# A change to a kernel

A Trainium2 kernel in Tile for eight cores. Each change is traced through the code before it is run; then its result is given, and at the end why.

## The inputs

From the reference program:

~~~python
D_MODEL = 1024
BATCH = 1
SEQ = 512
DEPTH = 2
N_GROUPS = 4
GROUP_WIDTH = D_MODEL // N_GROUPS
D_MIX = N_GROUPS * GROUP_WIDTH
HEAD_DIM = 64
N_HEADS_G = GROUP_WIDTH // HEAD_DIM
RWKV_LORA = 32
RWKV_DECAY_SCALE = math.exp(-0.5)
RWKV_LNX_EPS = 64e-5
RWKV_IN = 3 * GROUP_WIDTH + 2 * RWKV_LORA
RWKV_COLS = RWKV_IN + GROUP_WIDTH
BRANCH_COLS = 4 * GROUP_WIDTH
W_IN_COLS = RWKV_COLS + 3 * BRANCH_COLS
CONV_WIDTH = 3
MOBA_BLOCK = 256
MOBA_TOPK = 3
MOBA_QBLOCK = 128
RET_CHUNK = 128
REL_BUCKETS = 32
REL_MAX_DIST = 128
NORM_EPS = 1e-6
kernel_name = "hymba_style_rwkv7_conv_moba_retnet_hybrid"
_drawn_inputs = setup_float32
def setup_float32(seed: int = 0) -> dict:
    key = jax.random.key(0)
    ks = jax.random.split(key, 17)
    f32 = jnp.float32
    nrm = lambda k, shape: jax.random.normal(k, shape, f32)
    G, L = GROUP_WIDTH, RWKV_LORA
    return {
        "x": nrm(ks[0], (BATCH, SEQ, D_MODEL)),
        "norm_w": 1.0 + 0.02 * nrm(ks[1], (DEPTH, D_MODEL)),
        "w_in": nrm(ks[2], (DEPTH, D_MODEL, W_IN_COLS)) * D_MODEL ** -0.5,
        "w_out": nrm(ks[3], (DEPTH, D_MIX, D_MODEL)) * D_MIX ** -0.5,
        "rwkv_mu": jax.random.uniform(ks[4], (DEPTH, RWKV_IN), f32),
        "rwkv_w0": 0.5 * nrm(ks[5], (DEPTH, G)),
        "rwkv_w2": nrm(ks[6], (DEPTH, L, G)) * 0.5 * L ** -0.5,
        "rwkv_a0": 0.5 * nrm(ks[7], (DEPTH, G)),
        "rwkv_a2": nrm(ks[8], (DEPTH, L, G)) * 0.5 * L ** -0.5,
        "rwkv_k_k": 0.85 + 0.05 * nrm(ks[9], (DEPTH, G)),
        "rwkv_k_a": 1.0 + 0.05 * nrm(ks[10], (DEPTH, G)),
        "rwkv_r_k": 0.1 * nrm(ks[11], (DEPTH, N_HEADS_G, HEAD_DIM)),
        "rwkv_lnx_w": 1.0 + 0.02 * nrm(ks[12], (DEPTH, G)),
        "rwkv_lnx_b": 0.02 * nrm(ks[13], (DEPTH, G)),
        "conv_w": nrm(ks[14], (DEPTH, CONV_WIDTH, G)) * CONV_WIDTH ** -0.5,
        "rel_bias": 0.5 * nrm(ks[15], (REL_BUCKETS, N_HEADS_G)),
        "final_norm_w": 1.0 + 0.02 * nrm(ks[16], (D_MODEL,)),
    }
def setup_float32(seed=0):
    import zlib
    import numpy as np
    out = dict(_drawn_inputs(seed))
    spreads = {}
    factors = {'rwkv_k_k': 8.0,
     'rwkv_lnx_w': 6.953,
     'rwkv_lnx_b': 6.882,
     'final_norm_w': 8.165,
     'rel_bias': 3.522}
    for name, (base, spread) in spreads.items():
        noise = np.random.default_rng([zlib.crc32(name.encode()), seed]).standard_normal(out[name].shape)
        drawn = base * np.exp(spread * noise) if base else spread * noise
        out[name] = __import__('jax').numpy.asarray(drawn.astype(out[name].dtype))
    for name, factor in factors.items():
        out[name] = (out[name] * factor).astype(out[name].dtype)
    return out
def setup_inputs():
    return {k: jnp.asarray(v).astype(jnp.bfloat16) for k, v in setup_float32(0).items()}
~~~

## The kernel

This version passes the check below. Parts that the changes do not touch are left out, as marked.

~~~python
import math
import ml_dtypes
import numpy as np
import concourse.bass as bass
from concourse import mybir
bf = mybir.dt.bfloat16
f32 = mybir.dt.float32
ACT = mybir.ActivationFunctionType
OP = mybir.AluOpType
GROUPS = [list(range(8))]
T, D, L = 512, 1024, 2
C = 64
DECAY = math.exp(-0.5)
NEG = -1.0e30
NP_ = 14
(MU_R, MU_K, MU_V, MU_L, W0, A0, K_K, K_A, R_K, LNW, LNB, CW0, CW1, CW2) = range(NP_)
def input_shard_spec():
    hd = ("core_b", "hbm")
    return {
        "x": (None, ("core_a", "core_b", "hbm"), None),
        "rwkv_w0": (None, hd),
        "rwkv_w2": (None, None, hd),
# ... lines 23 to 32 left out
def _bucket(d):
    d = np.asarray(d)
    df = np.maximum(d, 1).astype(np.float32)
    large = 16 + (np.log(df / np.float32(16)) / np.float32(math.log(8.0)) * np.float32(16)).astype(np.int32)
    large = np.minimum(large, 31)
    return np.where(d < 16, d, large)
def _pack(parts, rows=128):
    offs, arrs, o = {}, [], 0
    for k, v in parts.items():
        offs[k] = (o, v.shape[1])
        arrs.append(v)
        o += v.shape[1]
    return offs, np.concatenate(arrs, 1).astype(ml_dtypes.bfloat16)
def _consts():
    eye = np.eye(128, dtype=np.float32)
# ... lines 48 to 53 left out
    rw = {
# ... lines 55 to 58 left out
        "scanm": np.tile((np.arange(256) % 64 != 0).astype(np.float32), (128, 1)),
# ... lines 60 to 64 left out
    th = (1.0 / (10000.0 ** np.linspace(0.0, 1.0, 32, dtype=np.float32))).astype(np.float32)
    ang = (np.arange(T, dtype=np.float32)[:, None] * th[None, :]).astype(np.float32)
    cs = np.repeat(np.cos(ang.astype(np.float64)).T, 2, axis=0)
    sn = np.repeat(np.sin(ang.astype(np.float64)).T, 2, axis=0)
    at = {
        "flip": eye[::-1].copy(),
        "swp": swp,
        "cos": np.concatenate([np.ones((64, T)), cs], 0),
# ... lines 73 to 75 left out
    for m in range(639):
        dist = 511 - m
        if dist >= 0:
            oneh[int(_bucket(dist)), m] = 1.0
        else:
            oneh[32, m] = NEG
    return _pack(common), _pack(rw), _pack(at), oneh.astype(ml_dtypes.bfloat16)
def _decay_tables():
    out = np.zeros((4, 128, T), np.float32)
    s = np.arange(128)[:, None]
    t = np.arange(T)[None, :]
    for h in range(4):
        lg = math.log(1.0 - 2.0 ** (-5.0 - h))
        out[h] = np.where(t >= s, np.exp(lg * np.maximum(t - s, 0)), 0.0)
    return out.reshape(512, T).astype(ml_dtypes.bfloat16)
def kernel(tc, ins, outs):
    nc = tc.nc
    V, S, G, PE = nc.vector, nc.scalar, nc.gpsimd, nc.tensor
    pid = nc.partition_id()
    (co, carr), (ro, rarr), (ao, aarr), oarr = _consts()
    NT = max(rarr.shape[1], aarr.shape[1])
# ... lines 97 to 110 left out
    SYNC = mybir.DependencyInfo(mybir.DependencyClass.Sync, mybir.DependencyReason.DATA)
    with contextlib.ExitStack() as es:
        pool = es.enter_context(tc.sbuf_pool(name="glob", bufs=1))
        dpool = es.enter_context(tc.tile_pool(name="dr", bufs=1, space=bass.MemoryType.DRAM))
        def sb(shape, dt, name):
            return pool.tile(shape, dt, name=name)
        h64 = (pid % 4) * 64
        isat = pid // 4
        warmup = sb([128, 1], f32, "warmup")
        V.memset(warmup[:], 0.0)
        xs = sb([128, 512], bf, "xs")
        nc.sync.dma_start(out=xs[0:64, :], in_=ins["x"][0][:, 0:512])
        nc.scalar.dma_start(out=xs[64:128, :], in_=ins["x"][0][:, 512:1024])
        S.activation(warmup[:], warmup[:], ACT.Tanh)
        pairt = sb([128, 128], f32, "pairt")
        cst = sb([128, carr.shape[1]], bf, "cst")
        nc.gpsimd.dma_start(out=cst[:], in_=cdram[:, :])
        nws = [sb([128, 512], bf, f"nw{l}") for l in range(3)]
        def load_nw(l, eng):
            src = ins["norm_w"][l] if l < 2 else ins["final_norm_w"]
            src = src[0:D]
            src = bass.AP(tensor=src.tensor, offset=src.offset, ap=[[512, 2], [0, 64], [1, 512]])
            return [eng.dma_start(out=nws[l][:], in_=src)]
        nc.sync.dma_start(out=pairt[:], in_=pdram[:, :])
        load_nw(0, nc.sync)
        tcst = sb([128, NT], bf, "tcst")
        K = {k: cst[:, o:o + n] for k, (o, n) in co.items()}
        K.update({k: tcst[:, o:o + n] for k, (o, n) in list(ro.items()) + list(ao.items())})
        wts = [sb([128, 8, 9, 64], bf, f"wt{l}") for l in range(L)]
        wos = [sb([128, 8, 1024], bf, f"wo{l}") for l in range(L)]
        held = []
        def load_w(l, slots, eng, hold=False):
            wv = ins["w_in"][l].rearrange("(k p) c -> p k c", p=128)
            for q in slots:
                rwo = (0, None, 256, 1088, 512, 1344, 832, 1600, 1856)[q]
                ato = (2112, 3136, 2368, 3392, 2624, 3648, 2880, 3904, 2112)[q]
                if q == 1:
                    base = isat * (ato - 768) + isat * h64 + 768
                else:
                    base = h64 + isat * (ato - rwo) + rwo
                i = eng.dma_start(out=wts[l][:, :, q, :], in_=wv[:, :, bass.ds(base, 64)])
                if hold:
                    held.append(i)
        def load_wo(l):
            wov = ins["w_out"][l].rearrange("(a e c p) n -> e a p c n", a=2, e=2, c=4, p=64)
            for e in range(2):
                for a in range(2):
                    held.append(nc.sync.dma_start(out=wos[l][64 * e:64 * e + 64, 4 * a:4 * a + 4, :], in_=wov[e, a]))
        prow = sb([2, NP_, 64], bf, "prow")
        lw = sb([128, 2, 64], bf, "lw")
# ... lines 161 to 172 left out
        def late_params():
            held.append(nc.gpsimd.dma_start(out=oneh[:], in_=odram[:, :]))
            held.append(nc.gpsimd.dma_start(out=prow[:, 0:3, :], in_=ins["rwkv_mu"][:, 0:768].rearrange("l (i h) -> l i h", i=3)[:, :, bass.ds(h64, 64)]))
            for p, v in ((K_K, "rwkv_k_k"), (K_A, "rwkv_k_a"), (LNW, "rwkv_lnx_w"), (LNB, "rwkv_lnx_b")):
                held.append(nc.gpsimd.dma_start(out=prow[:, p, :], in_=ins[v][:, :]))
            held.append(nc.gpsimd.dma_start(out=prow[:, R_K, :], in_=ins["rwkv_r_k"][:, 0, :]))
            held.append(nc.gpsimd.dma_start(out=prow[:, CW0:CW0 + 3, :], in_=ins["conv_w"][:, :, :]))
            held.append(V.tensor_copy(lw[64:128, :, :], lw[0:64, :, :]))
        dect = sb([128, 512], bf, "dect")
        bv = sb([1, 640], bf, "bv")
        bdram = dpool.tile([1, 640], bf, name="bdram")
# ... lines 184 to 189 left out
        rblk = [sb([128, 128], bf, f"rblk{l}") for l in range(L)]
        psb0 = tc.psum_pool(name="psb0", bufs=1)
        psb = psb0.__enter__()
        NOSYNC = mybir.DependencyInfo(mybir.DependencyClass.NoSync, mybir.DependencyReason.DATA)
        def prm_cols(psum, lo, hi):
            pps = psum([128, hi - lo, 2], bf)
            for i in range(lo, hi):
                for th in range(2):
                    PE.transpose(pps[64 * th:64 * th + 64, i - lo, :], prow[:, i, :], K["eye"][0:2, 0:2])
            V.tensor_copy(prm[:, lo:hi, :], pps[:])
        def params(psum):
            prm_cols(psum, 0, A0 + 1)
            V.tensor_scalar(omu[:], prm[:, 0:4, :], -1.0, 1.0, OP.mult, OP.add)
            V.tensor_scalar(hwa[:], prm[:, W0:A0 + 1, :], 0.5, None, OP.mult)
        def params2(psum):
            prm_cols(psum, A0 + 1, NP_)
            V.tensor_scalar(hka[:, 0, :], prm[:, K_A, :], 0.5, None, OP.mult)
            V.tensor_scalar(hka[:, 1, :], prm[:, K_A, :], -0.5, 1.0, OP.mult, OP.add)
        def warm(psum, n, rhs=None, after=None):
            wps_ = psum([128, 256])
            if rhs is None:
                rhs = last_pl[0][:].rearrange("p b t -> p (b t)")
            for i in range(n):
                for d in range(2):
                    m = PE.matmul(wps_[64 * d:64 * d + 64, :], lhsT=K["eye"][:, 64 * d:64 * d + 64], rhs=rhs, start=True, stop=True)
                    if after is not None and i + d == 0:
                        tc.add_manual_dep(m.ins, after.ins.name, NOSYNC, reason="filler behind this")
        last_pl = [None]
        def bias_table(psum):
            for i, (a, b) in enumerate(((0, 512), (512, 640))):
                bps = psum([1, 512])
                PE.matmul(bps[:, 0:b - a], lhsT=rb[:], rhs=oneh[:, a:b], start=True, stop=True)
                S.copy(bv[:, a:b], bps[:, 0:b - a])
            nc.sync.dma_start(out=bdram[:], in_=bv[:])
            bsrc = bdram[0:1, 0:512]
            bsrc = bass.AP(tensor=bsrc.tensor, offset=bsrc.offset, ap=[[1, 128], [1, 512]])
            nc.sync.dma_start(out=btab[:], in_=bsrc)
        hT = [sb([128, 8, 4, 64], bf, f"hT{d}") for d in range(2)]
        ymine = sb([128, 512], bf, "ymine")
        yall = sb([128, 8, 64], bf, "yall")
        fin = [sb([128, 8, 256], bf, f"fin{d}") for d in range(2)]
        mhalf = sb([128, 4], f32, "mhalf")
        V.memset(mhalf[:], -0.5)
        QRI = sb([128, 4, 3, 64], bf, "QRI")
        ysq = sb([128, 4, 65], f32, "ysq")
        HPZ = sb([128, 4, 2, 64], f32, "HPZ")
        halo = sb([128, 4], f32, "halo")
        Pt = sb([128, 4, 65], f32, "Pt")
        rsb = sb([128, 512], f32, "rsb")
        qsc = sb([128, 2], f32, "qsc")
        def init_consts():
            V.memset(ysq[:, :, 64:65], 64e-5)
            V.memset(Pt[:, :, 0:1], 1.0)
            V.memset(halo[0:64, :], 0.0)
            V.memset(rsb[0:64, :], 1.0)
            V.memset(qsc[0:64, 0:1], 0.125)
            V.memset(qsc[64:128, 0:1], 1.0)
            V.memset(qsc[0:64, 1:2], 1.0)
            V.memset(qsc[64:128, 1:2], 0.125)
        def rstd(xin, name, psb, split=False):
            junk = pool.tile([128, 512], bf, name="junk", tag="junk")
            junk2 = pool.tile([128, 256], bf, name="junk2", tag="junk2")
            ss = pool.tile([128, 1], f32, name=f"ss{name}")
            nps = psb.tile([128, 1], f32, name="nps", tag="p0")
            if split:
                ss2 = pool.tile([128, 1], f32, name=f"ssb{name}")
                S.activation(junk[:, 0:256], xin[:, 0:256], ACT.Square, accum_out=ss[:])
                V.scalar_tensor_tensor(junk2[:], xin[:, 256:512], 1.0, xin[:, 256:512], OP.mult, OP.mult, accum_out=ss2[:])
                PE.matmul(nps[:], lhsT=pairt[:], rhs=ss2[:], start=True, stop=False)
            else:
                S.activation(junk[:], xin[:], ACT.Square, accum_out=ss[:])
            m = PE.matmul(nps[:], lhsT=pairt[:], rhs=ss[:], start=not split, stop=True)
            warm(lambda sh: psb.tile(sh, f32, name='wm', tag='p2'), 5, K["eye"].unsqueeze(1).broadcast_to([128, 2, 128]), m)
            rst = pool.tile([128, 1], f32, name=f"rst{name}")
            ms = pool.tile([128, 1], f32, name=f"ms{name}")
            V.tensor_scalar(ms[:], nps[:], 1e-6, None, OP.add)
            G.tensor_tensor(rst[:], ms[:], mhalf[:, 0:1], OP.pow)
            return rst
        def boundary(xin, nw, name, psb, split=False):
            rst = rstd(xin, name, psb, split)
            xnw = pool.tile([128, 512], bf, name="xnw", tag="xnw")
            V.tensor_tensor(xnw[:], xin[:], nw[:], OP.mult)
            rdg = pool.tile([128, 128], bf, name="rdg", tag="rdg")
            V.tensor_scalar(rdg[:], K["eye"], rst[:], None, OP.mult)
            tps = psb.tile([128, 4, 2, 64], f32, name="tps", tag="p1b")
            for b in range(4):
                m2 = PE.matmul(tps[:, b].rearrange("p d t -> p (d t)"), lhsT=xnw[:, 128 * b:128 * b + 128], rhs=rdg[:], start=True, stop=True)
            pls = []
            for d in range(2):
                pl = pool.tile([128, 4, 64], bf, name=f"pl{d}", tag=f"pl{d}")
                c = (S.copy if d == 0 else V.tensor_copy)(pl[:], tps[:, :, d, :])
                pls.append((pl, c))
            with tc.collective(replica_groups=GROUPS, shared_outs=[hT[0][:], hT[1][:]], sems=2) as cc:
                for d in range(2):
                    cc.remote_dma_broadcast_einops(
                        hT[d][:].rearrange("p r k t -> p r (k t)"), pls[d][0][:].rearrange("p b t -> p (b t)"),
                        remote_sem=cc.sems[d], repeat="R p f -> S p R f")
                for d in range(2):
                    cc.wait_inc(cc.sems[d], 16, acquire=[hT[d][:]])
            last_pl[0] = pls[0][0]
            if not split:
                warm(lambda sh: psb.tile(sh, f32, name="wm", tag="p2"), 8, xs[:, 0:256], m2)
            return pls[1][1]
        def hx(k, th):
            return hT[k // 4][:, 4 * th:4 * th + 4, k % 4, :]
        def rwkv(l):
            wt = wts[l]
            def P(i):
                return prm[:, i, l:l + 1]
            with contextlib.ExitStack() as e2:
                wp = e2.enter_context(tc.sbuf_pool(name=f"rw{l}", bufs=1))
                pp = e2.enter_context(tc.psum_pool(name=f"rp{l}", bufs=1))
                def w(name, shape=(128, 256), dt=bf):
                    return wp.tile(list(shape), dt, name=f"{name}_{l}")
                cnt = [0, 0]
                def ps(shape, dt=f32):
                    cnt[0] += 1
                    return pp.tile(shape, dt, name=f"ps{cnt[0]}_{l}", tag=f"b{cnt[0] % ring[0]}")
                ring = [6]
                def side(shape, dt=f32):
                    cnt[1] += 1
                    return pp.tile(shape, dt, name=f"sd{cnt[1]}_{l}", tag=f"s{cnt[1] % 2}")
                TH = (slice(0, 64), slice(64, 128))
                def proj(wfn, half, p):
                    for k in range(4 * half, 4 * half + 4):
                        for th in range(2):
                            PE.matmul(p[TH[th]], lhsT=wfn(k), rhs=hx(k, th), start=k == 0, stop=k == 7)
                def side_half(q, half, p):
                    proj(lambda k: wt[:, k, q, :], half, p)
                def mix(p, mi, out):
                    t1 = wp.tile([128, 256], f32, name=f"mx{mi}_{l}")
                    S.activation(t1[:], p[:], ACT.Copy, scale=omu[:, mi, l:l + 1])
                    V.tensor_copy(halo[64:128, mi:mi + 1], p[0:64, 255:256])
                    V.scalar_tensor_tensor(out[:, 1:256], p[:, 0:255], P(mi), t1[:, 1:256], OP.mult, OP.add)
                    V.scalar_tensor_tensor(out[:, 0:1], halo[:, mi:mi + 1], P(mi), t1[:, 0:1], OP.mult, OP.add)
                def v3(t):
                    return t[:].rearrange("p (c t) -> p c t", c=4)
                def dmm(out, lh, rh, start=True, stop=True, cs_=range(4)):
                    for c in cs_:
                        for th in range(2):
                            PE.matmul(out(TH[th], c), lhsT=lh(TH[th], c), rhs=rh(TH[th], c), start=start, stop=stop)
                mask4 = K["mask"].rearrange("p (a t) -> p a t", a=2).unsqueeze(1).broadcast_to([128, 4, 2, 64])
                maskl4 = K["maskl"].unsqueeze(1).broadcast_to([128, 4, 64])
                eye4 = K["eye64"].unsqueeze(1).broadcast_to([128, 4, 64])
                ey = K["eye"]
                if l == 0:
                    G.tensor_copy(QRI[:, :, 2, :], eye4)
                    G.memset(HPZ[:], 0.0)
                warm(ps, 6)
                man = tc.manual_schedule(engines={mybir.EngineType.PE, mybir.EngineType.Activation, mybir.EngineType.DVE, mybir.EngineType.Pool})
                man.__enter__()
                wfs = [lambda k: wt[:, k, 1, :], lambda k: wt[:, k, 2, :], lambda k: wt[:, k, 0, :], lambda k: wt[:, k, 4, :]]
                lo, pk, pr, pv = [ps([128, 256]) for _ in range(4)]
                for f, p in zip(wfs, (lo, pk, pr, pv)):
# ... lines 344 to 418 left out
                tg, pgc = w("tg"), w("pgc")
                cc_ = w("cc", (128, 258))
                cu = w("cu", (128, 258))
                side_half(6, 0, pg)
                side_half(6, 1, pg)
                side_half(7, 0, ph)
                S.copy(pbs[:], pb)
                S.copy(cc_[:, 2:258], pc)
                S.activation(tg[:], pg, ACT.Tanh, scale=0.5)
                n1p = ps([128, 4, 64])
                dmm(lambda s, c: n1p[s, c], lambda s, c: QRI[s, c, 0, :], lambda s, c: nB[s, c])
                N1 = w("N1", (128, 4, 64))
                V.tensor_tensor(N1[:], n1p[:], maskl4, OP.mult)
                MK = w("MK", (128, 4, 2, 64))
                kps = ps([128, 4, 2, 64])
                dmm(lambda s, c: kps[s, c], lambda s, c: Kt[s, c], lambda s, c: QRI[s, c, 0:2, :])
                V.tensor_tensor(MK[:], kps[:], mask4, OP.mult)
                tq = ps([128, 4, 64], bf)
# ... lines 437 to 439 left out
                X0 = w("X0", (128, 4, 2, 64))
                S.copy(X0[:, :, 0, :], tq[:])
                ntp = ps([128, 4, 64], bf)
                for c in range(4):
                    for th in range(2):
                        PE.transpose(ntp[TH[th], c, :], N1[TH[th], c, :], ey[TH[th], 64 * th:64 * th + 64])
                NT = w("NT", (128, 4, 64))
                S.copy(NT[:], ntp[:])
                Vt = w("Vt", (128, 4, 64))
                tv = ps([128, 4, 64])
                vm3 = v3(vm)
                for c in range(4):
                    for th in range(2):
                        PE.matmul(tv[TH[th], c, :], lhsT=vm3[TH[th], c, :], rhs=K["vcen"][TH[th], :], start=True, stop=True)
                S.copy(Vt[:], tv[:])
                Ktok = w("Ktok", (128, 4, 64))
                MB = w("MB", (128, 4, 2, 64))
                def tok_major(dst, src):
                    t_ = ps([128, 4, 64], bf)
                    for c in range(4):
                        for th in range(2):
                            PE.transpose(t_[TH[th], c, :], src[TH[th], c, :], ey[TH[th], 64 * th:64 * th + 64])
                    S.copy(dst, t_[:])
                def arb():
                    ab_ = ps([128, 4, 64])
                    dmm(lambda s, c: ab_[s, c], lambda s, c: nB[s, c], lambda s, c: QRI[s, c, 1, :])
                    V.tensor_tensor(MB[:, :, 0, :], ab_[:], mask4[:, :, 1, :], OP.mult)
                xprev = [X0[:, 0:2]]
                xa = lambda s, c: X0[s, c]
                def square(lev, Pn, PT_):
                    q1 = ps([128, 4, 64])
                    dmm(lambda s, c: q1[s, c], lambda s, c: Pn[s, c, :], lambda s, c: PT_[s, c, :])
                    P1 = w(f"P1{lev}", (128, 4, 64))
                    V.tensor_copy(P1[:], q1[:])
                    P0 = None
                    if lev < 4:
                        q0 = ps([128, 4, 64])
                        dmm(lambda s, c: q0[s, c], lambda s, c: PT_[s, c, :], lambda s, c: Pn[s, c, :])
                        P0 = w(f"P0{lev}", (128, 4, 64))
                        S.copy(P0[:], q0[:])
                    return P0, P1
                def apply(lev, xacc, PT_):
                    xpa, xpb = ps([128, 2, 2, 64]), ps([128, 2, 2, 64])
                    na, nb = w(f"Xa{lev}", (128, 2, 2, 64)), w(f"Xb{lev}", (128, 2, 2, 64))
                    for c in range(4):
                        for th in range(2):
# ... lines 486 to 488 left out
                            if c >= 2:
                                PE.matmul(o, lhsT=ey[s, 64 * th:64 * th + 64], rhs=xacc(s, c), start=False, stop=True)
                    V.tensor_tensor(na[:], xpa[:], xprev[0], OP.add)
                    S.copy(nb[:], xpb[:])
                    xprev[0] = na[:]
                    return lambda s, c: (na, nb)[c // 2][s, c % 2]
                Pn, PT_ = N1, NT
                Pq = square(0, Pn, PT_)
                av = ps([128, 4, 64])
                dmm(lambda s, c: av[s, c], lambda s, c: MK[s, c, 0, :], lambda s, c: Vt[s, c, :])
                S.copy(X0[:, :, 1, :], av[:])
                side_half(7, 1, ph)
                rk, gs = w("rk"), w("gs")
# ... lines 502 to 504 left out
                for lev in range(5):
                    nxt = square(lev + 1, *Pq) if lev < 4 else None
                    xa = apply(lev, xa, PT_)
                    PT_ = Pq[1]
                    Pq = nxt
                    if lev == 0:
                        tok_major(Ktok[:], Kt)
                        tok_major(MB[:, :, 1, :], nB)
                        V.tensor_scalar(rblk[l][:], K["blk"], P(R_K), None, OP.mult)
                        S.copy(pgc[:], pg)
                    if lev == 1:
                        arb()
                        S.activation(tg[:], tg[:], ACT.Copy, bias=1.0)
                        S.copy(cu[:, 2:258], ph)
                        G.tensor_tensor(gs[:], tg[:], pgc[:], OP.mult)
                        G.tensor_scalar(gl[:], gs[:], P(LNW), 0.5, OP.mult, OP.mult)
# ... lines 521 to 523 left out
                    if lev >= 1 and lev < 4:
                        V.tensor_scalar(cdg[l][:, lev - 1, :], K["eye"], P(CW0 + lev - 1), None, OP.mult)
                    if lev == 2:
                        pcg_ = side([128, 2, 256])
                        pcg, bo = pcg_[:, 0], pcg_[:, 1]
                        side_half(8, 0, pcg)
                    if lev == 3:
                        side_half(8, 1, pcg)
                        S.activation(tcg[:], pcg, ACT.Tanh, scale=0.5)
                xa = apply(5, xa, PT_)
                def ZW(s, c, a):
                    return xa(s, c)[:, a, :]
                gfa, gfb = ps([128, 2, 2, 64]), ps([128, 2, 2, 64])
                FGa = w("FGa", (128, 2, 2, 64))
                FGb = w("FGb", (128, 2, 2, 64))
                SG = w("SG", (128, 4, 2, 64))
                def gfmm(c):
                    for th in range(2):
                        s = TH[th]
                        o = (gfa, gfb)[c // 2][s, c % 2]
                        PE.matmul(o, lhsT=ZW(s, c, 0), rhs=MB[s, c, :, :], start=True, stop=c < 2)
                        if c >= 2:
                            PE.matmul(o, lhsT=ey[s, 64 * th:64 * th + 64], rhs=QRI[s, c, 1:3, :], start=False, stop=True)
                gfmm(0)
                gfmm(1)
                hp = ps([128, 4, 64])
                for c in range(4):
                    for th in range(2):
                        s = TH[th]
                        PE.matmul(hp[s, c], lhsT=Ktok[s, c, :], rhs=Vt[s, c, :], start=True, stop=False)
                        PE.matmul(hp[s, c], lhsT=MB[s, c, 1, :], rhs=ZW(s, c, 1), start=False, stop=True)
                gfmm(2)
                gfmm(3)
                V.tensor_tensor(FGa[:], gfa[:], QRI[:, 0:2, 1:3, :], OP.add)
                V.tensor_tensor(HPZ[:, :, 0, :], hp[:], Pt[:, :, 64:65].broadcast_to([128, 4, 64]), OP.mult)
                S.copy(FGb[:], gfb[:])
                def FG(s, c, a):
                    return (FGa, FGb)[c // 2][s, c % 2, a, :]
                g0 = ps([128, 64])
                for th in range(2):
# ... lines 564 to 570 left out
                S.activation(c3[:], cvp[:], ACT.Copy, scale=0.5)
                S.copy(pcs[:], pcg)
                S.activation(tcg[:], tcg[:], ACT.Copy, bias=1.0)
                G.tensor_tensor(c3[:], c3[:], pbs[:], OP.mult)
                G.tensor_tensor(pcs[:], pcs[:], tcg[:], OP.mult)
                yT = pp.tile([128, 4, 64], f32, name=f"yT_{l}", tag="b4")
                yp = pp.tile([128, 4, 64], f32, name=f"yp_{l}", tag="b5")
                ring[0] = 4
                def yterm(n, th, c):
                    s = TH[th]
                    first = c == 0 and n == 0
                    last = n == (1 if th == 0 and c == 0 else 2)
                    a, b = ((lambda: (MK[s, c, 1, :], Vt[s, c, :])), (lambda: (MB[s, c, 0, :], ZW(s, c, 1))), (lambda: (FG(s, c, 0), Sx(th, c))))[n]()
                    PE.matmul(yp[s, c], lhsT=a, rhs=b, start=first, stop=last, skip_group_check=True)
                    PE.matmul(yT[s, c], lhsT=b, rhs=a, start=first, stop=last, skip_group_check=True)
                H1 = TH[1]
                S1 = w("S1", (128, 4, 64))
                def Sx(th, c):
                    return SG[TH[0], c, 0, :] if th == 0 else S1[TH[1], c, :]
                for j in (1, 2):
                    sp = ps([128, 2, 64])
# ... lines 592 to 594 left out
                    if j == 1:
# ... lines 596 to 598 left out
                        for th in range(2):
                            G.tensor_tensor(ymine[64:128, 256 * th:256 * th + 256], c3[TH[th], :], pcs[TH[th], :], OP.mult)
                    for c in range(4):
                        for th in range(2):
# ... lines 603 to 609 left out
                GT = w("GT", (128, 3, 64))
                S.copy(GT[H1], gt[H1])
                for c in range(1, 4):
                    yterm(2, 0, c)
                sa = ps([128, 3, 64])
                for j in range(3):
                    PE.matmul(sa[H1, j, :], lhsT=GT[H1, j, :], rhs=S1[H1, 0, :], start=True, stop=True)
                V.tensor_tensor(S1[H1, 1:4, :], sa[H1], SG[H1, 1:4, 0, :], OP.add)
                warm(ps, 2, SG[:, 2:4].rearrange("p c a t -> p (c a t)"))
                for c in range(4):
                    yterm(2, 1, c)
                S.activation(ysq[:, :, 0:64], yp[:], ACT.Square, scale=0.125)
                st = w("st", (128, 4), f32)
                V.tensor_reduce(st[:], ysq[:], mybir.AxisListType.X, OP.add)
                yr = w("yr", (128, 4))
                G.tensor_tensor(yr[:], st[:], mhalf[:], OP.pow)
                warm(ps, 8, SG[:, 2:4].rearrange("p c a t -> p (c a t)"))
                yg = w("yg", dt=f32)
                V.tensor_tensor(yg[:], yT[:].rearrange("p c t -> p (c t)"), gl[:], OP.mult)
                rbp = ps([128, 256])
                for c in range(4):
                    for th in range(2):
                        PE.matmul(rbp[TH[th], 64 * c:64 * c + 64], lhsT=yr[TH[th], c:c + 1].broadcast_to([64, 64]), rhs=ey[TH[th], 64 * th:64 * th + 64], start=True, stop=True)
                y1 = w("y1")
                V.tensor_tensor(y1[:], yg[:], rbp[:], OP.mult)
                for th in range(2):
                    V.tensor_tensor(ymine[0:64, 256 * th:256 * th + 256], y1[TH[th], :], bg[TH[th], :], OP.add)
                warm(ps, 10, yr[:].unsqueeze(2).broadcast_to([128, 4, 64]))
                man.__exit__(None, None, None)
        def attn(l):
            wt = wts[l]
            with contextlib.ExitStack() as e2:
                wp = e2.enter_context(tc.sbuf_pool(name=f"at{l}", bufs=1))
                pp = e2.enter_context(tc.psum_pool(name=f"ap{l}", bufs=1))
                def w(name, shape=(128, 512), dt=bf):
                    return wp.tile(list(shape), dt, name=f"{name}_{l}")
                cnt = [0]
                ring = [0]
                def ps(shape, dt=f32):
                    cnt[0] += 1
                    return pp.tile(shape, dt, name=f"as{cnt[0]}_{l}", tag=f"b{cnt[0] % 7}")
                U = slice(64, 128)
                man = tc.manual_schedule(engines={mybir.EngineType.PE, mybir.EngineType.Activation, mybir.EngineType.DVE, mybir.EngineType.Pool})
                man.__enter__()
                warm(ps, 6)
                hall = lambda k: hT[k // 4][:, :, k % 4, :]
                def proj_half(p, q, half):
                    for k in range(4 * half, 4 * half + 4):
                        PE.matmul(p[:], lhsT=wt[:, k, 2 * q:2 * q + 2, :].rearrange("p a b -> p (a b)"), rhs=hall(k), start=k == 0, stop=k == 7)
                pq, pk = ps([128, 512]), ps([128, 512])
                proj_half(pq, 0, 0)
                proj_half(pk, 1, 0)
                proj_half(pq, 0, 1)
                proj_half(pk, 1, 1)
                if l == 0:
# ... lines 665 to 668 left out
                def rot_a(r, name):
                    sp = ps([128, 512])
                    PE.matmul(sp[U, :], lhsT=K["swp"][U, 64:128], rhs=r[U, :], start=True, stop=True)
                    t1, t2 = w(name + "1"), w(name + "2")
                    G.tensor_tensor(t1[U, :], r[U, :], K["cos"][U, :], OP.mult)
                    V.tensor_tensor(t2[U, :], sp[U, :], K["sin"][U, :], OP.mult)
                    return t1, t2
                def rot_b(t, name):
                    ro = w(name + "3")
                    V.tensor_tensor(ro[U, :], t[0][U, :], t[1][U, :], OP.add)
                    return ro
                pvt = ps([128, 4, 128])
                def vproj(tt):
                    for k in range(8):
                        for e in range(2):
                            PE.matmul(pvt[64 * e:64 * e + 64, tt, :], lhsT=hT[k // 4][:, 2 * tt + e, k % 4, :], rhs=wt[:, k, 4:6, :], start=k == 0, stop=k == 7)
                scs, mxs, exs, ens = {}, {}, {}, {}
                PT = w("PT", (128, 4, 512))
                def score(i):
                    n = 128 * (i + 1)
                    sc = ps([128, 512])
                    PE.matmul(sc[:, 0:n], lhsT=K["flip"], rhs=btab[:, 512 - n:512], start=True, stop=False)
                    PE.matmul(sc[:, 0:n], lhsT=qr[0:64, 128 * i:128 * i + 128], rhs=kr[0:64, 0:n], start=False, stop=True)
                    scs[i] = sc
                def soft(i):
                    n = 128 * (i + 1)
                    mx = w(f"mx{i}", (128, 1), f32)
                    V.tensor_reduce(mx[:], scs[i][:, 0:n], mybir.AxisListType.X, OP.max, negate=True)
                    ex = w(f"ex{i}", (128, n))
                    sm = w(f"sm{i}", (128, 1), f32)
                    S.activation(ex[:], scs[i][:, 0:n], ACT.Exp, bias=mx[:], accum_out=sm[:])
                    exs[i] = (ex, sm)
                def normp(i):
                    n = 128 * (i + 1)
                    ex, sm = exs[i]
                    rc = w(f"rc{i}", (128, 1), f32)
                    V.reciprocal(rc[:], sm[:])
                    en = w(f"en{i}", (128, n))
                    V.tensor_scalar(en[:], ex[:], rc[:], None, OP.mult)
                    ens[i] = en
                def trans(i):
                    tp = ps([128, 4, 128], bf)
                    for kb in range(i + 1):
                        PE.transpose(tp[:, kb, :], ens[i][:, 128 * kb:128 * kb + 128], K["eye"])
                    (V.tensor_copy if i % 2 == 0 else S.copy)(PT[:, 0:i + 1, 128 * i:128 * i + 128], tp[:, 0:i + 1, :])
                tq_ = rot_a(qr, "rq")
                vproj(0)
# ... lines 716 to 725 left out
                vt = w("vt", (128, 4, 128))
                S.copy(vt[:], pvt[:])
                RT = w("RT", (128, 4, 512))
                for kb in range(4):
# ... lines 730 to 741 left out
                po = pp.tile([128, 512], f32, name=f"po_{l}", tag="b7")
# ... lines 743 to 752 left out
                rv = w("rv", (128, 4), f32)
                V.tensor_scalar(rv[:], vp[:], 1.0 / 64, 1e-6, OP.mult, OP.add)
                rr = w("rr", (128, 4))
                G.tensor_tensor(rr[:], rv[:], mhalf[:], OP.pow)
                normp(1)
                normp(0)
                trans(1)
                trans(0)
                tg = w("tg")
                S.activation(tg[:], pg[:], ACT.Tanh, scale=0.5)
                gs = w("gs")
                V.scalar_tensor_tensor(gs[:], tg[:], 1.0, pg[:], OP.add, OP.mult)
                for kb in range(4):
                    PE.matmul(po[0:64, 128 * kb:512], lhsT=vt[:, kb, 0:64], rhs=PT[:, kb, 128 * kb:512], start=kb == 0, stop=kb == 3)
                rbp = ps([128, 512])
                for i in range(4):
                    PE.matmul(rbp[U, 128 * i:128 * i + 128], lhsT=rr[:, i:i + 1].broadcast_to([128, 64]), rhs=K["eye"], start=True, stop=True)
                S.copy(rsb[U, :], rbp[U, :])
                y1 = w("y1")
                V.tensor_tensor(y1[:], po[:], rsb[:], OP.mult)
                V.scalar_tensor_tensor(ymine[:], y1[:], 0.5, gs[:], OP.mult, OP.mult)
                warm(ps, 24, PT[:, 0, 256:512])
                man.__exit__(None, None, None)
        init_consts()
        plc = boundary(xs, nws[0], "0", psb, split=True)
        late_params()
        load_w(0, [3, 5], nc.sync, hold=True)
        held.append(nc.sync.dma_start(out=tcst[:, NT1:NT], in_=tdram[bass.ds(isat * 128, 128), NT1:NT]))
        load_w(0, [6, 7, 8], nc.sync, hold=True)
        held.append(nc.sync.dma_start(out=dect[:], in_=ddram[bass.ds((pid % 4) * 128, 128), :]))
        held.extend(load_nw(1, nc.sync))
        load_wo(0)
        load_w(1, [1, 2, 0, 4, 3, 5, 6, 7, 8], nc.sync, hold=True)
        held.extend(load_nw(2, nc.sync))
        load_wo(1)
        for i in held:
            tc.add_manual_dep(i.ins, plc.ins.name, SYNC, reason="after the first exchange starts")
        psb0.__exit__(None, None, None)
        xadd = [xs]
        for l in range(L):
            with tc.If(pid >= 4 if l == 0 else pid < 4) as cmp:
                (attn, rwkv)[l](l)
            with cmp.Else():
                (rwkv, attn)[l](l)
            with tc.collective(replica_groups=GROUPS, shared_outs=[yall[:]], sems=1) as cc:
                (recv,) = cc.sems
                cc.remote_dma_broadcast_einops(yall[:], ymine[:], remote_sem=recv, rearrange="R p (S t) -> S p R t")
                cc.wait_inc(recv, 16, acquire=[yall[:]])
            psbc = tc.psum_pool(name=f"psb{l + 1}", bufs=1)
            psb = psbc.__enter__()
            ops_ = psb.tile([128, 512], f32, name="ops", tag="p1")
            for n, xa in enumerate(xadd):
                for d in range(2):
                    PE.matmul(ops_[64 * d:64 * d + 64, :], lhsT=K["eye"][:, 64 * d:64 * d + 64], rhs=xa[:], start=n == 0, stop=False)
            for r in range(8):
                for d in range(2):
                    m = PE.matmul(ops_[64 * d:64 * d + 64, :], lhsT=yall[:, r, :], rhs=wos[l][:, r, 512 * d:512 * d + 512], start=False, stop=r == 7)
            warm(lambda sh: psb.tile(sh, f32, name="wm", tag="p2"), 2, xs[:, 0:256], m)
            if l == 0:
                boundary(ops_, nws[1], "1", psb)
                xhi = sb([128, 512], bf, "xhi")
                S.copy(xhi[:], ops_[:])
                xlo = sb([128, 512], bf, "xlo")
                V.tensor_tensor(xlo[:], ops_[:], xhi[:], OP.subtract)
                xadd = [xhi, xlo]
            else:
                rst = rstd(ops_, "2", psb)
                hn = []
                for d in range(2):
                    h = sb([128, 256], bf, f"hn{d}")
                    V.scalar_tensor_tensor(h[:], ops_[:, 256 * d:256 * d + 256], rst[:], nws[2][:, 256 * d:256 * d + 256], OP.mult, OP.mult)
                    hn.append(h)
            psbc.__exit__(None, None, None)
        with tc.collective(replica_groups=GROUPS, shared_outs=[fin[0][:], fin[1][:]], sems=2) as cc:
            for d in range(2):
                cc.remote_dma_broadcast_einops(fin[d][:], hn[d][:], remote_sem=cc.sems[d], repeat="R p f -> S p R f")
            for d in range(2):
                cc.wait_inc(cc.sems[d], 16, acquire=[fin[d][:]])
        ov = outs[0][0].rearrange("(r t) (d e f) -> e d t r f", r=8, d=2, e=2)
        for e in range(2):
            for d in range(2):
                (nc.sync if d else nc.scalar).dma_start(out=ov[e, d], in_=fin[e][64 * d:64 * d + 64, :, :])
~~~

## The check

Each version is built for the chip and then run in the instruction-level simulator with its race detector on. The run must end, and the outputs must be finite and agree with the reference within bounds. A version can fail by a data race, a semaphore race, a deadlock, NaN or inf, wrong values, a read of memory that it has not written, or a refusal by the build. The simulator fills memory that was never written with NaN and refuses most reads of bytes that still belong to an earlier tile. Tile gives a tile its slot at its first write; tiles of one tag take their slots in the order in which the code first writes them, while other ready work may be reordered; a deadlock over slots is found when the kernel is built.

## Change 1, to the kernel above

~~~diff
--- before.py
+++ after.py
@@ -224,9 +224,9 @@
             bsrc = bdram[0:1, 0:512]
             bsrc = bass.AP(tensor=bsrc.tensor, offset=bsrc.offset, ap=[[1, 128], [1, 512]])
             nc.sync.dma_start(out=btab[:], in_=bsrc)
-        hT = [sb([128, 8, 4, 64], bf, f"hT{d}") for d in range(2)]
+        hTs = [[sb([128, 8, 4, 64], bf, f"hT{l}{d}") for d in range(2)] for l in range(L)]
         ymine = sb([128, 512], bf, "ymine")
-        yall = sb([128, 8, 64], bf, "yall")
+        yalls = [sb([128, 8, 64], bf, f"yall{l}") for l in range(L)]
         fin = [sb([128, 8, 256], bf, f"fin{d}") for d in range(2)]
         mhalf = sb([128, 4], f32, "mhalf")
         V.memset(mhalf[:], -0.5)
@@ -265,7 +265,7 @@
             V.tensor_scalar(ms[:], nps[:], 1e-6, None, OP.add)
             G.tensor_tensor(rst[:], ms[:], mhalf[:, 0:1], OP.pow)
             return rst
-        def boundary(xin, nw, name, psb, split=False):
+        def boundary(xin, nw, name, psb, cc, sems, hT, split=False):
             rst = rstd(xin, name, psb, split)
             xnw = pool.tile([128, 512], bf, name="xnw", tag="xnw")
             V.tensor_tensor(xnw[:], xin[:], nw[:], OP.mult)
@@ -276,24 +276,24 @@
                 m2 = PE.matmul(tps[:, b].rearrange("p d t -> p (d t)"), lhsT=xnw[:, 128 * b:128 * b + 128], rhs=rdg[:], start=True, stop=True)
             pls = []
             for d in range(2):
-                pl = pool.tile([128, 4, 64], bf, name=f"pl{d}", tag=f"pl{d}")
+                pl = pool.tile([128, 4, 64], bf, name=f"pl{d}{name}")
                 c = (S.copy if d == 0 else V.tensor_copy)(pl[:], tps[:, :, d, :])
                 pls.append((pl, c))
-            with tc.collective(replica_groups=GROUPS, shared_outs=[hT[0][:], hT[1][:]], sems=2) as cc:
-                for d in range(2):
-                    cc.remote_dma_broadcast_einops(
-                        hT[d][:].rearrange("p r k t -> p r (k t)"), pls[d][0][:].rearrange("p b t -> p (b t)"),
-                        remote_sem=cc.sems[d], repeat="R p f -> S p R f")
-                for d in range(2):
-                    cc.wait_inc(cc.sems[d], 16, acquire=[hT[d][:]])
+            for d in range(2):
+                cc.remote_dma_broadcast_einops(
+                    hT[d][:].rearrange("p r k t -> p r (k t)"), pls[d][0][:].rearrange("p b t -> p (b t)"),
+                    remote_sem=sems[d], repeat="R p f -> S p R f")
+            for d in range(2):
+                cc.wait_inc(sems[d], 16, acquire=[hT[d][:]])
             last_pl[0] = pls[0][0]
             if not split:
                 warm(lambda sh: psb.tile(sh, f32, name="wm", tag="p2"), 8, xs[:, 0:256], m2)
             return pls[1][1]
-        def hx(k, th):
-            return hT[k // 4][:, 4 * th:4 * th + 4, k % 4, :]
         def rwkv(l):
+            hT = hTs[l]
             wt = wts[l]
+            def hx(k, th):
+                return hT[k // 4][:, 4 * th:4 * th + 4, k % 4, :]
             def P(i):
                 return prm[:, i, l:l + 1]
             with contextlib.ExitStack() as e2:
@@ -637,6 +637,7 @@
                 warm(ps, 10, yr[:].unsqueeze(2).broadcast_to([128, 4, 64]))
                 man.__exit__(None, None, None)
         def attn(l):
+            hT = hTs[l]
             wt = wts[l]
             with contextlib.ExitStack() as e2:
                 wp = e2.enter_context(tc.sbuf_pool(name=f"at{l}", bufs=1))
@@ -774,7 +775,8 @@
                 warm(ps, 24, PT[:, 0, 256:512])
                 man.__exit__(None, None, None)
         init_consts()
-        plc = boundary(xs, nws[0], "0", psb, split=True)
+        with tc.collective(replica_groups=GROUPS, shared_outs=[hTs[0][0][:], hTs[0][1][:]], sems=2) as cc:
+            plc = boundary(xs, nws[0], "0", psb, cc, cc.sems, hTs[0], split=True)
         late_params()
         load_w(0, [3, 5], nc.sync, hold=True)
         held.append(nc.sync.dma_start(out=tcst[:, NT1:NT], in_=tdram[bass.ds(isat * 128, 128), NT1:NT]))
@@ -788,46 +790,47 @@
         for i in held:
             tc.add_manual_dep(i.ins, plc.ins.name, SYNC, reason="after the first exchange starts")
         psb0.__exit__(None, None, None)
-        xadd = [xs]
-        for l in range(L):
-            with tc.If(pid >= 4 if l == 0 else pid < 4) as cmp:
-                (attn, rwkv)[l](l)
+        plf = last_pl[0]
+        def layers(mixer, cc):
+            xadd = [xs]
+            an = mixer.__name__
+            last_pl[0] = plf
+            for l in range(L):
+                mixer(l)
+                yall = yalls[l]
+                cc.remote_dma_broadcast_einops(yall[:], ymine[:], remote_sem=cc.sems[l], rearrange="R p (S t) -> S p R t")
+                cc.wait_inc(cc.sems[l], 16, acquire=[yall[:]])
+                psbc = tc.psum_pool(name=f"psb{l + 1}{an}", bufs=1)
+                psb = psbc.__enter__()
+                ops_ = psb.tile([128, 512], f32, name="ops", tag="p1")
+                for n, xa in enumerate(xadd):
+                    for d in range(2):
+                        PE.matmul(ops_[64 * d:64 * d + 64, :], lhsT=K["eye"][:, 64 * d:64 * d + 64], rhs=xa[:], start=n == 0, stop=False)
+                for r in range(8):
+                    for d in range(2):
+                        m = PE.matmul(ops_[64 * d:64 * d + 64, :], lhsT=yall[:, r, :], rhs=wos[l][:, r, 512 * d:512 * d + 512], start=False, stop=r == 7)
+                warm(lambda sh: psb.tile(sh, f32, name="wm", tag="p2"), 2, xs[:, 0:256], m)
+                if l == 0:
+                    boundary(ops_, nws[1], f"1{an}", psb, cc, cc.sems[2:4], hTs[1])
+                    xhi = sb([128, 512], bf, f"xhi{an}")
+                    S.copy(xhi[:], ops_[:])
+                    xlo = sb([128, 512], bf, f"xlo{an}")
+                    V.tensor_tensor(xlo[:], ops_[:], xhi[:], OP.subtract)
+                    xadd = [xhi, xlo]
+                else:
+                    rst = rstd(ops_, f"2{an}", psb)
+                    for d in range(2):
+                        h = sb([128, 256], bf, f"hn{d}{an}")
+                        V.scalar_tensor_tensor(h[:], ops_[:, 256 * d:256 * d + 256], rst[:], nws[2][:, 256 * d:256 * d + 256], OP.mult, OP.mult)
+                        cc.remote_dma_broadcast_einops(fin[d][:], h[:], remote_sem=cc.sems[4 + d], repeat="R p f -> S p R f")
+                    for d in range(2):
+                        cc.wait_inc(cc.sems[4 + d], 16, acquire=[fin[d][:]])
+                psbc.__exit__(None, None, None)
+        with tc.collective(replica_groups=GROUPS, shared_outs=[yalls[0][:], yalls[1][:], hTs[1][0][:], hTs[1][1][:], fin[0][:], fin[1][:]], sems=6) as cc:
+            with tc.If(pid >= 4) as cmp:
+                layers(attn, cc)
             with cmp.Else():
-                (rwkv, attn)[l](l)
-            with tc.collective(replica_groups=GROUPS, shared_outs=[yall[:]], sems=1) as cc:
-                (recv,) = cc.sems
-                cc.remote_dma_broadcast_einops(yall[:], ymine[:], remote_sem=recv, rearrange="R p (S t) -> S p R t")
-                cc.wait_inc(recv, 16, acquire=[yall[:]])
-            psbc = tc.psum_pool(name=f"psb{l + 1}", bufs=1)
-            psb = psbc.__enter__()
-            ops_ = psb.tile([128, 512], f32, name="ops", tag="p1")
-            for n, xa in enumerate(xadd):
-                for d in range(2):
-                    PE.matmul(ops_[64 * d:64 * d + 64, :], lhsT=K["eye"][:, 64 * d:64 * d + 64], rhs=xa[:], start=n == 0, stop=False)
-            for r in range(8):
-                for d in range(2):
-                    m = PE.matmul(ops_[64 * d:64 * d + 64, :], lhsT=yall[:, r, :], rhs=wos[l][:, r, 512 * d:512 * d + 512], start=False, stop=r == 7)
-            warm(lambda sh: psb.tile(sh, f32, name="wm", tag="p2"), 2, xs[:, 0:256], m)
-            if l == 0:
-                boundary(ops_, nws[1], "1", psb)
-                xhi = sb([128, 512], bf, "xhi")
-                S.copy(xhi[:], ops_[:])
-                xlo = sb([128, 512], bf, "xlo")
-                V.tensor_tensor(xlo[:], ops_[:], xhi[:], OP.subtract)
-                xadd = [xhi, xlo]
-            else:
-                rst = rstd(ops_, "2", psb)
-                hn = []
-                for d in range(2):
-                    h = sb([128, 256], bf, f"hn{d}")
-                    V.scalar_tensor_tensor(h[:], ops_[:, 256 * d:256 * d + 256], rst[:], nws[2][:, 256 * d:256 * d + 256], OP.mult, OP.mult)
-                    hn.append(h)
-            psbc.__exit__(None, None, None)
-        with tc.collective(replica_groups=GROUPS, shared_outs=[fin[0][:], fin[1][:]], sems=2) as cc:
-            for d in range(2):
-                cc.remote_dma_broadcast_einops(fin[d][:], hn[d][:], remote_sem=cc.sems[d], repeat="R p f -> S p R f")
-            for d in range(2):
-                cc.wait_inc(cc.sems[d], 16, acquire=[fin[d][:]])
+                layers(rwkv, cc)
         ov = outs[0][0].rearrange("(r t) (d e f) -> e d t r f", r=8, d=2, e=2)
         for e in range(2):
             for d in range(2):
~~~

### Trace

1. Hunks in order.
 - `hT` becomes `hTs[l][d]` (four tiles of 4096 B per partition) and `yall` becomes `yalls[l]` (two of 1024 B).
 - `boundary` takes `cc, sems, hT`. Its `pl` tiles lose the tags `pl0`/`pl1` and get names containing `name`. Its own collective goes.
 - `hx` moves into `rwkv`; `rwkv` and `attn` bind `hT = hTs[l]`.
 - The first boundary is wrapped in a two-semaphore collective.
 - The layer loop becomes `layers(mixer, cc)`, traced once in an If and once in its Else, inside one collective with six semaphores. The mixer exchange, second boundary, output matmuls, final norm and final exchange now sit in the branches. New names carry `an`.

2. Does each core still run the same mixers? At l=0 the old code used `pid >= 4` for attn, else rwkv. At l=1, `pid < 4` took `(attn, rwkv)[1]`, rwkv, else attn. So cores 4 to 7 ran attn twice and cores 0 to 3 rwkv twice. `with tc.If(pid >= 4)` calls `layers(attn, cc)` and the Else `layers(rwkv, cc)`: the same assignment. The once-only work under `if l == 0` in rwkv (`QRI[:, :, 2, :]`, `HPZ`) precedes l=1 in the same branch. attn's `if l == 0` body is left out; it too precedes attn(1) on the same core.

3. Semaphores, by hand. First collective: `sems[0]`, `sems[1]` for hTs[0], each waited with 16. Second: l=0 uses `cc.sems[0]` for yalls[0]; boundary gets `cc.sems[2:4]`, so local indices 0 and 1 are 2 and 3, for hTs[1]; l=1 uses `cc.sems[1]` for yalls[1]; the final exchange uses 4 and 5. That is six, each used once per executed path, matching `sems=6`. Can core 2 in rwkv and core 6 in attn disagree? The index depends only on l and d, never on `mixer`, so all eight sources increment the same semaphore for the same buffer. The count 16 is the old one, with the same eight senders. No wait can be met by another exchange's increments, because no semaphore is reused on an executed path.

4. The semaphore waits appear twice in the text, once per branch. If the builder kept a running total over both texts, the Else would wait for 32. The printed lines do not show such a total, and the Trainium skill does not say. This stays as a residual risk, not a finding.

5. Can a fast core write a receive buffer too early? With one collective covering all exchanges, the entry is the only handshake visible, so a destination that is free from entry on is safe from an early peer write. The per-layer copies keep those reads off the second collective's destinations: `hTs = [[sb(...)...] for l in range(L)]`.

6. `ymine` stays single. Layer 0 broadcasts it, layer 1 overwrites it. The local `wait_inc(cc.sems[0], 16)` counts arrivals here, not departures from here, so it alone does not show that all peers got this core's data. Follow the chain: layer 1's ymine values come from projections of hTs[1], acquired after `wait_inc(sems[d], 16, acquire=[hT[d][:]])`. A peer's hTs[1] contribution comes from its `pl`, hence from `ops_`, hence from matmuls reading `yall[:, r, :]` for all r, after its own wait on all senders. Thus all eight hT arrivals imply that every peer received this core's layer-0 ymine. The early write of `ymine[64:128, ...]` in rwkv uses `c3`, `pcs`, also from hTs[1]. Ordered.

7. The `pl` sources. With the old tag and one slot, the boundary in the If would take the slot of the first `pl0`, yet the Else's `warm(ps, 6)` reads `last_pl[0]`, reset to `plf`. Names are now `pl00`, `pl01attn`, `pl01rwkv`, so the first tile stays live. `last_pl[0] = plf` runs at the start of each `layers`, so the Else never reads `pl01attn`, which its core would not have written. Closed.

8. Other names read across branches: `xadd` is local and begins as `[xs]`; at l=1 it is this branch's `xhi{an}`, `xlo{an}`, written before `psbc.__exit__`. `h` is `hn{d}{an}`, written just before its broadcast. `junk`, `junk2`, `xnw` and `rdg` keep their tags, but their uses end inside one `rstd` or `boundary`; no later reader holds an old one. The If-text tiles precede the Else-text tiles, but a core runs only one arm, and along its path the shared slots are handed on in code order.

9. Closures: `hx` reads the local `hT` of `rwkv`, and `proj` calls it within rwkv; `hall` and `vproj` read attn's. Indices are unchanged: d = k // 4 selects one of two [128, 8, 4, 64] tiles. Left-out lines in rwkv and attn would see the local name too.

10. PSUM: psb0 exits before the If. attn uses tags b0 to b7, eight banks, and its pool exits before `psb1attn` opens with p0, p1, p1b, p2: each at most 512 fp32 columns, one bank, four in all. rwkv's b0 to b5 plus s0, s1 are eight, closed likewise. `ops_` accumulates with start on n == 0 and stop at r == 7, as before; at l=1 the two xadd terms give start, then False. Each 64-row half covers its own quadrants, so one start does not clear the other's bits.

11. Operand legality: the matmuls, copies and Pool pow are the old ones. `G.tensor_tensor(rst..., ms..., mhalf...)` reads SBUF only, `nps` having been drained by VectorE. The remote sends read SBUF tiles.

12. Space: growth is 8192 (hT) + 1024 (yall) + 2048 (pl: six of 512 against two) + 2048 (xhi, xlo) + 1024 (hn), about 14 KiB. The large visible tiles are wos 32768, wts 18432, hTs 16384, fin 8192; the exact total cannot be formed with left-out lines, but the printed shapes leave wide room under the roughly 208 KiB that the Trainium skill's SBUF page gives.

13. Deadlock across cores? Every core follows yall0, hT1, yall1, fin in one order. Each send precedes its own wait: `cc.remote_dma_broadcast_einops(yall...)` then `wait_inc`; in boundary both sends precede both waits; at the end the two fin sends precede the two fin waits. No core waits on something that a peer sends only after this core's later step. The held loads depend on `plc`, a copy before the first exchange, outside the If.

14. After the If, `ov` stores read `fin[e]`, acquired in whichever branch ran, then the collective exits. Both branches write the same buffers.

15. Weighing: no fault follows from the printed lines. The riskiest access is the overwrite of `ymine` in layer 1 with the layer-0 collective still open, closed by the hTs[1] waits of step 6; next is the early peer write, which per-layer buffers keep off the layer-0 reads. What remains is how the builder treats an If inside a collective. The forecast is a pass.

Verdict before the run: it passes the check (chance of passing: 69 in 100).

### Result

The version passed the check.

## Why change 1 passed

A near version deadlocked:

~~~text
concourse.bass_interp.DeadlockException: Deadlock detected!
Tile pl0_632 (needed by I-633, InstTensorCopy from kernel.py::280) is waiting for a slot of tag 'pl0' (without tag= or offset=, a tile's tag is its name) of pool 'glob' (bufs=1); all of that tag's slots are held by pl0_218.
If the tiles on a line above must be live at the same time, raise bufs= for their tag or give some of them another tag.
Core 0, ins I-635, InstTensorCopy from kernel.py::280 deadlocked waiting for instruction I-633, InstTensorCopy from kernel.py::280 to complete in instruction I-635
[cut]
~~~

From that version to this one:

~~~diff
--- before.py
+++ after.py
@@ -277,5 +277,5 @@
             pls = []
             for d in range(2):
-                pl = pool.tile([128, 4, 64], bf, name=f"pl{d}", tag=f"pl{d}")
+                pl = pool.tile([128, 4, 64], bf, name=f"pl{d}{name}")
                 c = (S.copy if d == 0 else V.tensor_copy)(pl[:], tps[:, :, d, :])
                 pls.append((pl, c))
@@ -791,7 +791,9 @@
             tc.add_manual_dep(i.ins, plc.ins.name, SYNC, reason="after the first exchange starts")
         psb0.__exit__(None, None, None)
+        plf = last_pl[0]
         def layers(mixer, cc):
             xadd = [xs]
             an = mixer.__name__
+            last_pl[0] = plf
             for l in range(L):
                 mixer(l)
~~~

The weakest place is the first boundary's `d == 0` tile, `pl00` here, which layer 0's `warm(ps, 6)` still reads inside both arms through `last_pl[0]`; in the near version, which had no reset, only the attn arm read it. The rule comes from the message: an untagged tile's tag is its name, and with `bufs=1` a second tile of one tag waits until the first gives up its slot.

In the near version both boundaries used `tag=f"pl{d}"`. The message has `pl0_632`, needed by copy I-633, waiting on a slot held by `pl0_218`. Likely `pl0_218` is the first boundary's tile and `pl0_632` the one in the attn arm, the first later request; the message names no arm. Why that slot could not be given up inside an arm is not printed.

`name=f"pl{d}{name}"` gives `pl00`, `pl01attn` and `pl01rwkv` separate slots, so that wait is gone. `last_pl[0] = plf` does a second job: without it the Else's `warm` would read the tile that only the attn arm wrote. The rename without the reset was not run. In the original kernel the tag was shared safely because `boundary` stood after the If's join, outside both arms.

Each receive buffer otherwise has its own semaphore: the two of the first collective for `hTs[0]`, and `sems[0]` to `sems[5]` of the second for `yalls[l]`, `hTs[1]` and `fin[d]`.

On a chip. No chip run of this version is shown, and a pass in the simulator leaves that open.

The trace in hindsight. The forecast was right. Step 7 decided it: separate `pl` names give the arms' tiles slots of their own, so they need not wait for the first tile's, and `plf` keeps the Else off the attn arm's tile. Step 14 has one order wrong: `ov` stands after the `with tc.collective` block, so the collective exits before the stores; the stores still wait for `fin` after the join, so nothing turned on it. Step 7's picture joins the old tag to the reset, a mix that was not run; the near version had no reset, and its copy never got the slot that step 7 says it would take.

Step 4's doubt is settled: as called in this kernel, `wait_inc` only declares a count, and a dependent inside an arm waits for that arm's count, 16, not 32. The growth that step 12 lists recounts to 14336 bytes; it leaves out six more `[128, 1]` fp32 tiles (two each of `ss`, `ms` and `rst`), 24 bytes per partition before padding. Steps 2, 6 and 12 touch left-out lines; step 6 closes on printed dependencies. Step 8's handing on of shared slots rested on the order of first writes that the check's text gives, and the pass shows no slot deadlock in this build.

To carry over. When code that rewrites a single-slot tag moves into the arms of an If, check whether an earlier tile of that tag is still read inside either arm, and whether a Python variable carries the first arm's tile into the second arm's trace.
